# A change to a kernel

A Trainium2 kernel in raw Bass. Each change is traced through the code before it is run; then its result is given, and at the end why.

## The inputs

From the reference program:

~~~python
D_MODEL = 1024
BATCH = 1
SEQ = 2048
DEPTH = 1
DEC_BATCH = 8
DEC_SEQ = 8
PAST_LEN = 8192
PAGE_SIZE = 128
HEAD_DIM = 64
H_A = 8
Q_LORA = 384
KV_LORA = 256
QK_NOPE = 64
QK_ROPE = 32
V_HEAD = 64
H_B = 4
DILATED_PATTERNS = ((128, 1), (512, 4), (2048, 16))
WIN_MAX = 2048
ROT_DIM = HEAD_DIM // 4
H_C = 4
N_MEM = 256
MIX_A = H_A * V_HEAD
MIX_B = H_B * HEAD_DIM
MIX_C = H_C * HEAD_DIM
MIX_WIDTH = MIX_A + MIX_B + MIX_C
ROPE_THETA = 500000.0
EPS = 1e-6
Q_BLOCK = 128
ATT_SCALE = HEAD_DIM ** -0.5
MLA_SCALE = (QK_NOPE + QK_ROPE) ** -0.5
PROJ_SIZES = (Q_LORA, KV_LORA, QK_ROPE, MIX_B, MIX_B, MIX_B, MIX_C, MIX_WIDTH)
D_PROJ = sum(PROJ_SIZES)
SPLIT_POINTS = tuple(int(c) for c in np.cumsum(PROJ_SIZES)[:-1])
kernel_name = 'hymba_mla_dilated_memxattn_decode_step'
_drawn_inputs = setup_inputs
def setup_inputs(seed: int = 0) -> dict:
    key = jax.random.key(seed)
    ks = jax.random.split(key, 21)
    n_pages = PAST_LEN // PAGE_SIZE
    n_used = DEC_BATCH * n_pages
    n_pool = n_used + n_used // 4
    buf_len = min(WIN_MAX, PAST_LEN)
    def normal(k, shape, scale=1.0):
        return jax.random.normal(k, shape, jnp.float32) * scale
    def gain(k, n):
        return 1.0 + normal(k, (DEPTH, n), 0.01)
    page_table = jax.random.permutation(ks[5], n_pool)[:n_used].reshape(DEC_BATCH, n_pages).astype(jnp.int32)
    return {
        'x_prompt': normal(ks[0], (BATCH, SEQ, D_MODEL)),
        'x_sample': normal(ks[1], (DEC_BATCH, DEC_SEQ, D_MODEL)),
        'mem_prompt': normal(ks[2], (BATCH, N_MEM, D_MODEL)),
        'cache_ckv': normal(ks[3], (DEPTH, n_pool, PAGE_SIZE, KV_LORA)),
        'cache_krope': normal(ks[4], (DEPTH, n_pool, PAGE_SIZE, QK_ROPE)),
        'page_table': page_table,
        'cache_win_k': normal(ks[6], (DEPTH, DEC_BATCH, buf_len, H_B, HEAD_DIM)),
        'cache_win_v': normal(ks[7], (DEPTH, DEC_BATCH, buf_len, H_B, HEAD_DIM)),
        'cache_mem_k': normal(ks[8], (DEPTH, DEC_BATCH, N_MEM, H_C, HEAD_DIM)),
        'cache_mem_v': normal(ks[9], (DEPTH, DEC_BATCH, N_MEM, H_C, HEAD_DIM)),
        'norm_in': gain(ks[10], D_MODEL),
        'w_in': normal(ks[11], (DEPTH, D_MODEL, D_PROJ), D_MODEL ** -0.5),
        'q_a_norm': gain(ks[12], Q_LORA),
        'w_uq': normal(ks[13], (DEPTH, Q_LORA, H_A, QK_NOPE + QK_ROPE), Q_LORA ** -0.5),
        'kv_a_norm': gain(ks[14], KV_LORA),
        'w_uk': normal(ks[15], (DEPTH, KV_LORA, H_A, QK_NOPE), KV_LORA ** -0.5),
        'w_uv': normal(ks[16], (DEPTH, KV_LORA, H_A, V_HEAD), KV_LORA ** -0.5),
        'mem_norm': gain(ks[17], D_MODEL),
        'w_mem_kv': normal(ks[18], (DEPTH, D_MODEL, 2 * MIX_C), D_MODEL ** -0.5),
        'w_out': normal(ks[19], (DEPTH, MIX_WIDTH, D_MODEL), MIX_WIDTH ** -0.5),
        'norm_final': 1.0 + normal(ks[20], (D_MODEL,), 0.01),
    }
def setup_inputs(seed=0):
    import zlib
    import numpy as np
    out = dict(_drawn_inputs(seed))
    spreads = {}
    factors = {'cache_ckv': 7.248,
     'cache_krope': 8.0,
     'norm_in': 5.728,
     'q_a_norm': 8.0,
     'kv_a_norm': 5.792,
     'mem_norm': 5.769,
     'norm_final': 5.872}
    for name, (base, spread) in spreads.items():
        noise = np.random.default_rng([zlib.crc32(name.encode()), seed]).standard_normal(out[name].shape)
        drawn = base * np.exp(spread * noise) if base else spread * noise
        out[name] = jnp.asarray(drawn.astype(out[name].dtype))
    for name, factor in factors.items():
        out[name] = (out[name] * factor).astype(out[name].dtype)
    return out
~~~

## The kernel

This version passes the check below. Parts that the changes do not touch are left out, as marked.

~~~python
from collections import namedtuple
from contextlib import ExitStack
import math
import numpy as np
import concourse.bass as bass
from concourse import mybir
F32 = mybir.dt.float32
F32R = mybir.dt.float32r
I32 = mybir.dt.int32
ALU = mybir.AluOpType
ACT = mybir.ActivationFunctionType
AXX = mybir.AxisListType.X
AXY = mybir.AxisListType.XY
P = 128
D = 1024
DK = D // P
SEQ = 2048
NT_PROMPT = SEQ // P
DEC_B, DEC_T = 8, 8
NS = DEC_B * DEC_T
NT = NT_PROMPT + 1
TOK = NT * P
H_A, NOPE, ROPE, VH = 8, 64, 32, 64
QL, KVL = 384, 256
# ... lines 25 to 35 left out
UNIT = 32
# ... lines 37 to 53 left out
class Buffers:
# ... lines 55 to 58 left out
    def sb(self, name, shape, dt=F32, padded=True):
        tensor = self.stack.enter_context(self.nc.sbuf_tensor(f"{self.prefix}_{name}", shape, dt, side=self.side))
        if padded and -(-math.prod(shape[1:]) * 4 // UNIT) % 2:
            self.pad(name)
        return tensor
    def pad(self, name, size=UNIT):
        self.stack.enter_context(self.nc.sbuf_tensor(f"{self.prefix}_pad_{name}", [P, size // 4], F32, side=self.side))
    def ps(self, name, shape):
        return self.stack.enter_context(self.nc.psum_tensor(f"{self.prefix}_{name}", shape, F32))
    def sem(self, name):
        self.sems.append(self.nc.alloc_semaphore(f"{self.prefix}_{name}"))
        return self.sems[-1]
# ... lines 71 to 79 left out
def input_projection(nc, io, in_rms, mkT, mv, x_raw, ident, zero, owner, kept):
    RAW = 3
    with ExitStack() as stack:
# ... lines 83 to 91 left out
        rows = b.sb("rows", [P, 2, D])
# ... lines 93 to 97 left out
        cq, ckv, qc, kr = (feats[:, :, f * P:f * P + n] for f, n in ((FB_CQ, QL), (FB_CKV, KVL), (FB_QC, 256), (FB_KR, ROPE)))
# ... lines 99 to 125 left out
        w_high, w_low, gained, x_first, x_second, consts = (b.sem(n) for n in ("w_high", "w_low", "gained", "x_first", "x_second", "consts"))
# ... lines 127 to 136 left out
        link = Buffers(nc, stack, "link", owner=kept)
# ... lines 138 to 293 left out
        def _(dve):
# ... lines 295 to 305 left out
            def tile(n, k, u, acc_of, ahead=1, between=None):
                links = [0]
                def link(ins):
                    links[0] += 1
                    ins.then_inc(chain, 1)
                    dve.wait_ge(chain, n * CHAIN + links[0])
# ... lines 312 to 332 left out
                for j, (a, t) in enumerate(((x1, c16), (x2, s16), (x2, c16), (x1, s16))):
                    ins = dve.tensor_tensor(rt[:, j, :], a, t, ALU.mult)
# ... lines 335 to 341 left out
                for j, (a, t) in enumerate(((y1, c8), (y2, s8), (y2, c8), (y1, s8))):
                    ins = dve.tensor_tensor(bt[:, j, :, :], a, t, ALU.mult)
# ... lines 344 to 446 left out
class Host:
    CH, CW = 512, 256
    RAW = SEQ + 4 * CW
    KR = 8 * PAGE // P * ROPE
    EARLY = 3
    def __init__(self, b, zero, ident):
        self.buf, self.zero, self.ident = b.sb("buf", [P, self.RAW]), zero, ident
# ... lines 454 to 460 left out
class LatentWeights:
    CH = 512
# ... lines 463 to 479 left out
        self.wv_loaded, self.wk_loaded, self.wq_loaded, self.ckv_loaded, self.cq_loaded = (
            b.sem(n) for n in ("wv_loaded", "wk_loaded", "wq_loaded", "ckv_loaded", "cq_loaded"))
# ... lines 482 to 485 left out
def prompt_windows_and_memory(nc, io, mkT, mv, x_raw, projected, ahead, host, owner):
    REC = 256 + 2 * H_B
    NBUF, NREC, NPROBS, PART = 4, 6, 3, SEQ // 4
    SEGS = ("mem", "d16", "d4", "d1")
    SLOTS = [(seg, w) for seg in SEGS for w in range(NT_PROMPT)]
    NG = len(SLOTS)
# ... lines 492 to 518 left out
    with ExitStack() as stack:
# ... lines 520 to 530 left out
        probs = b.sb("probs", [P, NPROBS, H_B, 2 * P])
# ... lines 532 to 535 left out
        scores = b.ps("scores", [P, 2, 2, H_B // 2, 2 * P])
        turned = b.ps("turned", [P, 2, H_B, 2, HD])
        outs = b.ps("outs", [P, 4, P])
        back = b.ps("back", [P, 512])
        x_first, x_rest, loaded = projected.x_first, b.sem("x_rest"), b.sem("loaded")
        staged, scores_done, masked, exp_done = (b.sem(n) for n in ("staged", "scores_done", "masked", "exp_done"))
# ... lines 542 to 667 left out
        def tensor(pe, product):
# ... lines 669 to 705 left out
            def value(g):
                seg, w = SLOTS[g]
                n, u = blocks_of(g), g % 2
                pe.wait_ge(turned_act, g + 1)
                pe.wait_ge(turned_dve, g + 1)
                if g:
                    wait_out_kept(pe, g - 1)
                if seg != "mem":
                    v = g - NT_PROMPT
                    pe.wait_ge(v_loaded[v % NBUF], 32 * (v // NBUF + 1))
                for k in range(2):
                    for j in range(2 - n, 2):
                        for h in (2 * k, 2 * k + 1):
                            val = mv[:, j, h * HD:(h + 1) * HD] if seg == "mem" else v_tile[:, (g - NT_PROMPT) % NBUF, j, h * HD:(h + 1) * HD]
                            mm = pe.matmul(outs[HD * (h % 2):HD * (h % 2) + HD, k, :], val, probsT[:, u, h, j, :], start=j == 2 - n, stop=j == 1)
                mm.then_inc(out_done, 1)
# ... lines 722 to 823 left out
        rows = H_A * DEC_T
        self.q_lat = b.sb("q_lat", [P, 2, DEC_B, rows])
        self.q_rot = b.sb("q_rot", [P, DEC_B, rows])
        self.nb = b.sb("nb", [P, DEC_B, PAST // (8 * PAGE) + 1], padded=False)
# ... lines 828 to 831 left out
        self.q_loaded = [b.sem(f"q_loaded{i}") for i in range(2)]
# ... lines 833 to 836 left out
class PromptState:
    CH = 512
# ... lines 839 to 854 left out
def prompt_latent_projections(nc, io, prompt, sample, ahead, host, owner):
    CH = 512
# ... lines 857 to 865 left out
    Q = H_A * DEC_T
    by_head = lambda ap: ap.rearrange("p s (h t) -> p h s t", t=DEC_T)
    QK, KK = QL // P, KVL // P
    with ExitStack() as stack:
# ... lines 870 to 898 left out
        q_lat, q_rot, nb, total, acc_new = sample.q_lat, sample.q_rot, sample.nb, sample.total, sample.acc
# ... lines 900 to 903 left out
        ckv_loaded, ckv_high, ckv_low = ahead.ckv_loaded, ahead.ckv_high, ahead.ckv_low
# ... lines 905 to 908 left out
        kr_loaded, kr_high, kr_low = b.sem("kr_loaded"), prompt.kr_high, prompt.kr_low
# ... lines 910 to 1134 left out
        def vector(dve, first):
# ... lines 1136 to 1141 left out
            def link(ins, sem, v):
                ins.then_inc(sem, 1)
                dve.wait_ge(sem, v)
# ... lines 1145 to 1228 left out
def prompt_latent_attention(nc, io, prompt, sample, host, owner):
    QB = 2
    CW = QB * P
    CH = 512
# ... lines 1233 to 1300 left out
    with ExitStack() as stack:
# ... lines 1302 to 1304 left out
        probs = b.sb("probs", [P, 2, 2 * QB, SEQ])
# ... lines 1306 to 1321 left out
        NR = 8 * QB * 2
        LOWS = NR // 2
        lowest = b.sb("lowest", [P, LOWS, SEQ // CH])
        bias = b.sb("bias", [P, NR])
        total = b.sb("total", [P, NR])
        inv = b.sb("inv", [P, NR])
        scores = b.ps("scores", [P, 3, CH])
        turned = b.ps("turned", [P, 2, 2, CH])
        outs = b.ps("outs", [P, CH])
        k_loaded, q_loaded0, q_loaded1 = (b.sem(n) for n in ("k_loaded", "q_loaded0", "q_loaded1"))
        q_loaded = (q_loaded0, q_loaded1)
# ... lines 1333 to 1335 left out
        scores_done, masked, biased, exp_done = (b.sem(n) for n in ("scores_done", "masked", "biased", "exp_done"))
        ring_done, turned_act, turned_dve, pv_done, out_kept, inverted = (
# ... lines 1338 to 1422 left out
        def gpsimd(pool, given_back):
# ... lines 1424 to 1459 left out
            ckv_rows = io["cache_ckv"].rearrange("n (r m) c -> (n r) (m c)", m=8 * PAGE // P)
            kr_rows = io["cache_kr"].rearrange("n (r m) d -> (n r) (m d)", m=8 * PAGE // P)
# ... lines 1462 to 1470 left out
        def tensor(pe):
            def score(k):
# ... lines 1473 to 1486 left out
                kh, kl, kr = k_hi[m % 2][:, cols], k_lo[m % 2][:, cols], kr_parts[:, cols]
                parts = ((nh, kh), (rh, kr), (nh, kl), (nl, kh), (rl, kr))
                for a, (lhs, rhs) in enumerate(parts):
                    for s in range(2):
                        at = 2 * k + s
# ... lines 1492 to 1501 left out
            def turn(u, p):
# ... lines 1503 to 1506 left out
                for kb in range(2):
                    at = 2 * p + kb
# ... lines 1509 to 1520 left out
            def value(u, p):
                m, i = UNITS[u]
                g, r = pair_at[u, p], ring_at["turn", u, p]
                pe.wait_ge(turned_act, turns_until(r + 1))
                pe.wait_ge(turned_dve, r + 1)
                if p == 0 and u:
                    pe.wait_ge(out_kept, u)
                for kb in range(2):
                    at = 2 * p + kb
                    q0 = max(0, at - QB * i) * P
                    for s in range(2):
                        mm = pe.matmul(outs[64 * s:64 * s + 64, q0:CW], val[:, at, 2 * m + s, :],
                                       turned_into[g % RING][:, kb, s * CW + q0:(s + 1) * CW], start=at == 0, stop=at == 2 * PAIRS[u] - 1)
                mm.then_inc(pv_done, 1)
# ... lines 1535 to 1554 left out
        def scalar(act):
            def exponentials(u, j, s):
                at, w = ((u * QB + j) * 2 + s) % NR, s * QB + j
# ... lines 1558 to 1597 left out
        def vector(dve):
            def keep_scores(n):
                u, j, c, s = SCORES[n]
                i = UNITS[u][1]
                at, w, wide = ((u * QB + j) * 2 + s) % NR, s * QB + j, width(u, j, c)
# ... lines 1603 to 1648 left out
class LateWeights:
    PAGES_AHEAD = 5
    def __init__(self, b, host):
        self.ckv = b.sb("ckv", [P, self.PAGES_AHEAD - 1, 8, KVL])
        self.slots = [host.page.rearrange("p (m c) -> p m c", c=KVL)] + [self.ckv[:, i, :, :] for i in range(self.PAGES_AHEAD - 1)]
# ... lines 1654 to 1658 left out
        self.junk, self.y, self.rows = spare[:, D:], self.raw[0], self.pairs[1]
# ... lines 1660 to 1665 left out
        self.sample_mix = self.junk[0:NS, 0:MIX_A]
# ... lines 1667 to 1669 left out
def sample_attention(nc, io, sample, late, host, pages_ahead, stack, memory, owner):
    GK = 8 * PAGE
    NG = PAST // GK
    NP = DEC_B * NG
# ... lines 1674 to 1680 stand in the diff
    MEM = slice(Q + W, Q + 2 * W)
    M = GK // P
    HALF = M // 2
    PG = GK // PAGE
    CB = KVL // UNIT
    LAST = DEC_B - 1
    LEFT = LAST * PER_SAMPLE
    RIDES = {3: 0, 6: 1, 9: 2, 13: 3, 16: 4, 19: 5, 23: 6, 26: 7}
    MERGED = [[s for s in (2 * k, 2 * k + 1) if s < LAST] for k in range(4)]
    new = slice(SEQ, SEQ + NS)
    X_AT, MIX_AT, OUT_AT = 0, 2, 3
    TAIL = (4, 5, 4, 3, 4, 5, 7)
    b = Buffers(nc, stack, "dec", memory=memory, owner=owner)
# ... lines 1694 to 1705 stand in the diff
    swap = b.sb("swap", [P, P])
# ... lines 1707 to 1738 stand in the diff
    outs = b.ps("outs", [P, 512])
    by_block = p_turned[:].rearrange("p h (j q) -> p h j q", q=Q)
# ... lines 1741 to 1751 stand in the diff
    fin_link, fin_exp, swapped, merged, extra_read, last_swapped, last_merged, lat_kept, out_done, out_kept = (
        b.sem(n) for n in ("fin_link", "fin_exp", "swapped", "merged", "extra_read", "last_swapped", "last_merged", "lat_kept", "out_done", "out_kept"))
    win_k_loaded, win_v_loaded = b.sem("win_k_loaded"), b.sem("win_v_loaded")
    win_consts, ways_set, ways_loaded, ways_link, ways_log, q_zero, q_made = (
# ... lines 1756 to 1767 stand in the diff
    def sync(sp, output):
        feat = io["featT"].rearrange("(f p) t -> p f t", p=P)
# ... lines 1770 to 1775 left out
        def load_window(s):
# ... lines 1777 to 1785 left out
            load_rows(v_rows, "win_v", s, win_v_loaded)
# ... lines 1787 to 1791 left out
        sp.wait_ge(ways_set, 3)
        for dst, name in ((ways, "win_mult"), (ways_mask, "win_mask")):
# ... lines 1794 to 1800 stand in the diff
        sp.dma_start(late.gain[:], io["in_gain"]).then_inc(late.gate_loaded[0], 16)
        load_window(0)
        for s in range(1, DEC_B):
            load_window(s)
            if s + 1 < DEC_B:
                sp.wait_ge(scores_done, PER_SAMPLE * s)
                sample.load_queries(sp, io, s + 1)
        sp.wait_ge(win_turned, 8 * DEC_B)
        sp.wait_ge(win_acc, 2 * DEC_B)
        sp.wait_ge(win_exp_done, 2 * DEC_B)
        sp.dma_start(moved, acc_win[Q:Q + W, 0, :, :]).then_inc(win_moved, 16)
        sp.wait_ge(pv_done, NP - 6)
        sp.dma_start(late.x, io["xT"].rearrange("(k p) t -> p k t", p=P)[:, :, 0:P]).then_inc(late.x_loaded, 16)
        for i in range(4):
            sp.wait_ge(pv_done, NP - 5 + i)
            sp.dma_start(late.pairs[i], io["w_gate"][2 * i * P:(2 * i + 2) * P, :].rearrange("(k p) n -> p k n", p=P)).then_inc(late.gate_loaded[i], 16)
            if i == X_AT:
# ... lines 1818 to 1823 stand in the diff
                output.load_merged(sp)
# ... lines 1825 to 1833 left out
    def gpsimd(pool):
        ckv_rows = io["cache_ckv"].rearrange("n (r m) c -> (n r) (m c)", m=M)
        kr_rows = io["cache_kr"].rearrange("n (r m) d -> (n r) (m d)", m=M)
        def load_page(l):
            u = l % AHEAD
# ... lines 1839 to 1859 stand in the diff
        pool.wait_ge(scores_done, NPAIR - 1)
# ... lines 1861 to 1871 left out
        for h in range(H_B):
            rows, cols = slice(MEM.start + h * DEC_T, MEM.start + (h + 1) * DEC_T), slice(h * HD, (h + 1) * HD)
            pool.dma_start(mix[:, :, MIX_A + 256 + h * HD:MIX_A + 256 + (h + 1) * HD], acc_win[rows, 1, :, cols]).then_inc(win_stored, 16)
        pool.wait_ge(win_dve, DEC_B)
        for h in range(H_B):
            rows, cols = slice(h * DEC_T, (h + 1) * DEC_T), slice(h * HD, (h + 1) * HD)
            pool.dma_start(mix[:, :, MIX_A + h * HD:MIX_A + (h + 1) * HD], acc_win[rows, 0, :, cols]).then_inc(win_stored, 16)
    def lanes_of(k, c, r):
        tiles = REST_TILES if k else WIN_TILES
        return (restT if k else winT)[:, c, r * tiles * Q:(r + 1) * tiles * Q].rearrange("p (m k) -> p m k", k=Q)
# ... lines 1882 to 1898 stand in the diff
                        out = scores[h * Q:(h + 1) * Q, g, 0:2 * P]
                        if k < CB:
                            lhs = q_quad[lanes, s % 2, k, :]
                            rhs = turned[n % 2][lanes, :, h * HALF:(h + 1) * HALF, k * UNIT:(k + 1) * UNIT]
                            out = out.rearrange("q (i m t) -> q i m t", i=2, t=UNIT)
                        else:
                            lhs = q_rot[lanes, s, :]
# ... lines 1906 to 1912 stand in the diff
                pe.wait_ge(pT_kept, n)
            if rider_before(n) is not None:
                pe.wait_ge(win_pT_kept, 2 * rider_before(n) + 2)
            for j in range(M):
# ... lines 1917 to 1935 stand in the diff
                pe.wait_ge(win_kept_act, 4 * s + 2)
                pe.wait_ge(win_kept_dve, 4 * s + 2)
            else:
                pe.wait_ge(win_k_loaded, K_LOADS * (s + 1))
            for c in range(2):
                for m in range(tiles):
                    for r in range(2):
                        lanes = slice(r * Q, (r + 1) * Q)
                        mm = pe.transpose(scores[:, 2 * c + r, m * Q:(m + 1) * Q], k_rows[lanes, first + m, c * P:(c + 1) * P], ident[lanes, lanes])
# ... lines 1945 to 1970 left out
        def turn_rows_probs(n, s, k):
            pe.wait_ge(win_exp_done, 2 * s + k + 1)
            if k:
                pe.wait_ge(win_pT_kept, 2 * s + 1)
            else:
                pe.wait_ge(pT_kept, n)
            for j in range(REST_TILES if k else HALF):
                for h in range(2):
                    mm = pe.transpose(by_block[:, h, j, :], probs_win[h * Q:(h + 1) * Q, j, :], ident[h * Q:(h + 1) * Q, h * Q:(h + 1) * Q])
            if k:
                mm = pe.transpose(by_block[0:DEC_T, 0, 2, :], probs_win[0:Q, 2, 0:DEC_T], ident[0:Q, 0:Q])
            mm.then_inc(win_p_done, 1)
        def value_rows(n, s, k):
            pe.wait_ge(win_pT_kept, 2 * s + k + 1)
            if k:
                pe.wait_ge(win_v_loaded, V_LOADS * (s + 1))
                for j in range(2):
                    pe.matmul(side[0:Q, 0:KVL], pT_win[:, 1, j, 0:Q], v_rows[:, WIN_TILES + j, :], start=j == 0, stop=False)
                    pe.matmul(side[Q:, 0:KVL], pT_win[:, 1, j, Q:], mem_v[:, j, :], start=j == 0, stop=j == 1)
                mm = pe.matmul(side[0:Q, 0:KVL], pT_win[0:DEC_T, 1, 2, 0:Q], v_new[:], start=False, stop=True)
            else:
                pe.wait_ge(acc_done, n)
                pe.wait_ge(win_v_loaded, V_LOADS * (s + 1))
                for j in range(HALF):
                    for h in range(2):
                        mm = pe.matmul(outs[h * Q:(h + 1) * Q, 0:KVL], pT_win[:, 0, j, h * Q:(h + 1) * Q], v_rows[:, h * HALF + j, :],
                                       start=j == 0, stop=j == HALF - 1)
            mm.then_inc(win_valued, 1)
        def swap_stats(some):
            pe.matmul(extra_stats[:, 0, some], swap[:], nb[:, some, PER_SAMPLE], start=True, stop=True)
# ... lines 2001 to 2005 left out
        def merges(k):
            pe.wait_ge(fin_link, PAST_LINKS)
            pe.wait_ge(extra_read, 2 * k + 1)
            for j, s in enumerate(MERGED[k]):
                mm = merge(s, j)
# ... lines 2011 to 2045 stand in the diff
        swap_stats(slice(LAST, DEC_B)).then_inc(last_swapped, 1)
        for k in range(1, TAIL[0]):
            output.first_gates(pe, k)
        pe.wait_ge(fin_link, 2 * PAST_LINKS)
        merge(LAST, 1).then_inc(last_merged, 1)
# ... lines 2051 to 2059 stand in the diff
    def turned_of(k, c, r):
        return scores[:, 2 * c + r, 0:(REST_TILES if k else WIN_TILES) * Q].rearrange("p (m k) -> p m k", k=Q)
    def scalar(act, output):
        def keep_keys(s, k):
            for c in range(2):
# ... lines 2065 to 2067 left out
                act.activation(lanes_of(k, c, 0), turned_of(k, c, 0), ACT.Copy).then_inc(win_kept_act, 1)
        def keep_probs(n):
            act.wait_ge(p_done, n + 1)
            if n:
                act.wait_ge(pv_done, 2 * n)
            act.activation(pT[:].rearrange("p h j q -> p h (j q)"), p_turned[:], ACT.Copy).then_inc(pT_kept, 1)
# ... lines 2074 to 2084 stand in the diff
            act.activation(row, row, ACT.Exp, bias=nb_win[:, k, s:s + 1], scale=ATT_SCALE, accum_out=total_win[:, k, s:s + 1]).then_inc(win_exp_done, 1)
        def keep_rows_probs(s, k):
# ... lines 2087 to 2089 left out
            act.activation(pT_win[:, k, :, :].rearrange("p j (h q) -> p h j q", h=2), by_block[:, :, 0:HALF, :], ACT.Copy).then_inc(win_pT_kept, 1)
        def scale_rows(some):
            act.wait_ge(win_link, WIN_LINKS)
            for s in some:
                act.activation(acc_win[0:W, 0, s, 0:KVL], acc_win[0:W, 0, s, 0:KVL], ACT.Copy, scale=w_win[:, 0, s:s + 1]).then_inc(win_act, 1)
                act.activation(acc_win[MEM, 1, s, 0:KVL], acc_win[MEM, 1, s, 0:KVL], ACT.Copy, scale=mem_inv[MEM, s:s + 1]).then_inc(mem_scaled, 1)
        for n in range(NPAIR):
            s = rider_before(n)
# ... lines 2098 to 2103 stand in the diff
            if n == LEFT + 2:
                act.wait_ge(fin_link, 3)
# ... lines 2106 to 2112 stand in the diff
                keep_keys(RIDES[n], 0)
                keep_keys(RIDES[n], 1)
            if n == 1:
                act.wait_ge(ways_link, 1)
                act.activation(ways, ways, ACT.Ln).then_inc(ways_log, 1)
            if n == LEFT + 1:
                scale_rows(range(0, 4))
            if n == LEFT + 2:
                scale_rows(range(4, 8))
        for k in range(1, TAIL[2]):
            output.first_high(act, k)
        act.wait_ge(fin_link, PAST_LINKS + 3)
        act.activation(fall[:, :, LAST], fall[:, :, LAST], ACT.Exp, scale=-1.0).then_inc(fin_exp, 1)
        output.first_table(act)
        for k in range(TAIL[2], DK):
            output.first_high(act, k)
    def vector(dve, output):
        def link(ins, sem, v):
            ins.then_inc(sem, 1)
            dve.wait_ge(sem, v)
# ... lines 2133 to 2140 stand in the diff
                if l >= 4:
                    dve.wait_ge(scores_done, l // 2 - 1)
            if k < 2:
                some = slice(k * HALF, (k + 1) * HALF)
                dve.transpose(turned[l // 2 % 2][:, l % 2, some, :].rearrange("p m c -> p (m c)"), page_at(l)[:, some, :].rearrange("p m c -> p (m c)")).then_inc(k_turned, 1)
            else:
                dve.transpose(krT[:, l // 2 % 2, l % 2, :], kr[:, l % AHEAD, :] if l >= EARLY else host.pages_kr[l]).then_inc(k_turned, 1)
        def maxima(n):
            s, g = divmod(n, PER_SAMPLE)
            u = n % 2
            dve.wait_ge(scores_done, n + 1)
            link(dve.tensor_reduce(gmax[:, u:u + 1], scores[:, :, 0:2 * P], AXY, ALU.max), max_done, n + 1)
            dve.tensor_scalar(nb[:, s, g + 1:g + 2], gmax[:, u:u + 1], -MLA_SCALE, nb[:, s, g:g + 1], ALU.mult, ALU.min).then_inc(biased, 1)
        def maxima_of_rows(s, k):
            dve.wait_ge(win_scored, 2 * s + k + 1)
            if s or k:
                dve.wait_ge(win_p_done, 2 * s + k)
            lo, hi = (512, WAYS) if k else (0, 512)
            link(dve.tensor_tensor_reduce(probs_win[:].rearrange("p j k -> p (j k)")[:, 0:hi - lo], side[:, 0:hi - lo], ways_mask[:, lo:hi],
                                          1.0, LOWEST, ALU.add, ALU.max, gmax_win[:, k:k + 1]), win_max, 2 * s + k + 1)
            dve.tensor_scalar(nb_win[:, k, s:s + 1], gmax_win[:, k:k + 1], -ATT_SCALE, None, ALU.mult).then_inc(win_biased, 1)
        def keep_keys(s, k):
            for c in range(2):
                dve.wait_ge(win_turned, 8 * s + 4 * k + 2 * c + 2)
                if s:
                    dve.wait_ge(win_scored, 2 * s - 1 + k)
                dve.tensor_copy(lanes_of(k, c, 1), turned_of(k, c, 1)).then_inc(win_kept_dve, 1)
# ... lines 2168 to 2174 stand in the diff
            dve.scalar_tensor_tensor(acc[:, s, :], acc[:, s, :], shrink[:, n:n + 1], outs[:, 0:KVL], ALU.mult, ALU.add).then_inc(acc_done, 1)
        def accumulate_rows(s, k):
            dve.wait_ge(win_valued, 2 * s + k + 1)
            dve.tensor_copy(acc_win[:, k, s, 0:KVL], (side if k else outs)[:, 0:KVL]).then_inc(win_acc, 1)
        def window_queries():
            dve.wait_ge(q_zero, 1)
            dve.wait_ge(win_consts, 64)
            for at, src in ((0, qbT), (W, qcT)):
                for c in range(2):
                    dve.tensor_tensor(q_side[:, c, :, at:at + W].rearrange("p s (h t) -> p s h t", t=DEC_T),
# ... lines 2185 to 2200 left out
        def keep_merged(k):
            dve.wait_ge(merged, k + 1)
            for c in range(2):
                keep_latent(c, MERGED[k], 0).then_inc(extra_read, 1)
        def past_falls(some, across, k):
# ... lines 2206 to 2208 left out
            at = k * PAST_LINKS
# ... lines 2210 to 2212 left out
        def past_shares(some, across, k):
            at = k * PAST_LINKS
# ... lines 2215 to 2223 left out
        def window_falls():
            dve.wait_ge(win_moved, 16)
            dve.wait_ge(win_acc, 2 * DEC_B)
            first, second, rest = nb_win[0:W, 0, :], moved[:, :, KVL], nb_win[0:W, 1, :]
            link(dve.tensor_tensor(low_win[:], first, second, ALU.min), win_link, 1)
            link(dve.tensor_tensor(low_win[:], low_win[:], rest, ALU.min), win_link, 2)
            for k, ap in enumerate((first, second, rest)):
                dve.tensor_tensor(w_win[:, k, :], ap, low_win[:], ALU.subtract).then_inc(win_link, 1)
        def window_shares():
# ... lines 2233 to 2238 left out
            link(dve.reciprocal(den_win[:], den_win[:]), win_link, 11)
            dve.tensor_tensor(w_win[:], w_win[:], den_win[:].rearrange("q (o s) -> q o s", o=1).broadcast_to([W, 3, DEC_B]), ALU.mult).then_inc(win_link, 1)
            dve.reciprocal(mem_inv[MEM, :], total_win[MEM, 1, :]).then_inc(win_link, 1)
        def combine(s):
            mine = acc_win[0:W, 0, s, 0:KVL]
            dve.wait_ge(win_link, 13)
            dve.wait_ge(win_act, s + 1)
            link(dve.scalar_tensor_tensor(mine, moved[:, s, 0:KVL], w_win[:, 1, s:s + 1], mine, ALU.mult, ALU.add), win_link, 14 + s)
            dve.scalar_tensor_tensor(mine, acc_win[0:W, 1, s, 0:KVL], w_win[:, 2, s:s + 1], mine, ALU.mult, ALU.add).then_inc(win_dve, 1)
        for l in range(2):
            for k in range(3):
                turn_keys(l, k)
        for n in range(NPAIR):
            s = rider_before(n)
# ... lines 2253 to 2274 stand in the diff
            elif n:
                accumulate(n - 1)
            if n == 1:
# ... lines 2278 to 2294 stand in the diff
            if n in RIDES:
                keep_keys(RIDES[n], 0)
                accumulate(n)
                keep_keys(RIDES[n], 1)
        keep_merged(3)
        for k in range(1, TAIL[3]):
            output.first_low(dve, k)
        accumulate(NPAIR - 1)
# ... lines 2303 to 2319 left out
def output_projection(nc, io, in_rms, late, host, samples, stack, owner):
# ... lines 2321 to 2327 left out
    x_raw, junk, out, rows = late.x, late.junk, late.y, late.rows
# ... lines 2329 to 2338 left out
    LAST = NT - 1
# ... lines 2340 to 2344 left out
    consts, w_high, w_low = b.sem("consts"), b.sem("w_high"), b.sem("w_low")
# ... lines 2346 to 2350 left out
        b.sem(n) for n in ("gate_done", "silu_done", "gated_done", "blocks_turned", "mixed_loaded", "high_done", "low_done", "y_done"))
    summed, squared, meansq, root, inverted, normed, stored, out_free = (
        b.sem(n) for n in ("summed", "squared", "meansq", "root", "inverted", "normed", "stored", "out_free"))
    biased, last_stored, first_turned = b.sem("biased"), b.sem("last_stored"), b.sem("first_turned")
# ... lines 2355 to 2383 left out
        rows = io["w_out"].rearrange(split_feature, q=4, f=UNIT)[k]
# ... lines 2385 to 2664 left out
def program(nc, io):
    with ExitStack() as stack:
# ... lines 2667 to 2671 left out
        with ExitStack() as memory_stack:
# ... lines 2673 to 2681 left out
            sample = SampleState(Buffers(nc, sample_stack, "sample", side="right", owner=keep))
# ... lines 2683 to 2717 left out
        late = LateWeights(Buffers(nc, stack.enter_context(ExitStack()), "late", owner=keep), host)
# ... lines 2719 to 2747 left out
def window_multiplicity():
    rows = [16 * (16 * g + p % 16) + p // 16 for g in range(6) for p in range(P)] + list(range(1536, WIN + DEC_T))
    mult = np.zeros((DEC_T, len(rows)), np.float32)
    at = {r: j for j, r in enumerate(rows)}
# ... lines 2752 to 2774 left out
OUTS = {"y_out": (TOK, D), "ckv_out": (TOK, KVL), "kr_out": (TOK, ROPE), "wk_out": (TOK, 256), "wv_out": (TOK, 256),
        "mk_out": (NMEM, 256), "mv_out": (NMEM, 256)}
def kernel(x_prompt, x_sample, mem_prompt, cache_ckv, cache_krope, page_table, cache_win_k, cache_win_v,
# ... lines 2778 to 2804 left out
    arrays, io = {}, {}
# ... lines 2806 to 2808 left out
        io[name] = nc.dram_tensor(f"in_{name}", a.shape, mybir.dt.from_np(a.dtype), kind="ExternalInput").ap()
    for name, shape in OUTS.items():
        io[name] = nc.dram_tensor(name, shape, F32, kind="ExternalOutput").ap()
    for name, shape in SCRATCH.items():
        io[name] = nc.dram_tensor(name, shape, F32).ap()
    program(nc, io)
    res = run_bass_kernel_spmd(nc, [arrays], core_ids=[0]).results[0]
    y, ckv, kr, wk, wv, mk, mvo = (np.asarray(res[n]) for n in OUTS)
# ... lines 2817 to 2823 left out
~~~

## The check

Each version is built for the chip and then run in the instruction-level simulator with its race detector on. The run must end, and the outputs must be finite and agree with the reference within bounds. A version can fail by a data race, a semaphore race, a deadlock, NaN or inf, wrong values, a read of memory that it has not written, or a refusal by the build. The simulator fills memory that was never written with NaN and refuses most reads of bytes that still belong to an earlier tile.

## Change 1, to the kernel above

~~~diff
--- before.py
+++ after.py
@@ -1674,7 +1674,7 @@
     NPAIR, PER_SAMPLE = NP // 2, NG // 2
     Q = H_A * DEC_T
     W = H_B * DEC_T
-    AHEAD = 7
+    AHEAD = 8
     SPARSE, WIN_TILES, REST_TILES = 6, 8, 2
     REST = REST_TILES * P + DEC_T
     WAYS = WIN_TILES * P // 2 + REST
@@ -1694,12 +1694,13 @@
     rows_of = sample.rows_of
     ident = host.ident
     ident2 = b.sb("ident2", [P, Q])
-    w_v = b.sb("w_v", [P, H_A * 2, VH])
+    w_v = [sample.q_rot[:], sample.q_lat[:].rearrange("p r s q -> p (r s) q")[:, 0:H_A, :]]
     shared = b.sb("shared", [P, DEC_B, Q])
     latT = b.sb("latT", [P, 2, H_A, NS])
+    pT = b.sb("pT", [P, 2, M, Q])
     keysT = b.sb("keysT", [P, 2, M, KVL])
     turned = [late.turned, keysT[:]]
-    more = b.sb("more", [P, 2, M, KVL])
+    acc_win = b.sb("acc_win", [P, 2, DEC_B, KVL + 2])
     gmax, gmax_win = b.sb("gmax", [P, 2]), b.sb("gmax_win", [P, 2])
     shrink = b.sb("shrink", [P, NPAIR])
     part = b.sb("part", [P, NPAIR])
@@ -1707,32 +1708,31 @@
     other = b.sb("other", [P, 2, DEC_B])
     low, den, share = (b.sb(n, [P, DEC_B]) for n in ("low", "den", "share"))
     fall, z = (b.sb(n, [P, 2, DEC_B]) for n in ("fall", "z"))
-    acc_win = b.sb("acc_win", [P, 2, DEC_B, KVL + 2])
-    kr = b.sb("kr", [P, AHEAD, M * ROPE])
-    krT = b.sb("krT", [P, 2, 2, M * ROPE])
+    more = b.sb("more", [P, 3, M, KVL])
     qbT, kbT, qcT = (b.sb(n, [P, 2, NS]) for n in ("qbT", "kbT", "qcT"))
     own_head = b.sb("own_head", [P, 2 * H_B])
     low_win, den_win = b.sb("low_win", [W, DEC_B]), b.sb("den_win", [W, DEC_B])
     w_win, z_win = b.sb("w_win", [W, 3, DEC_B]), b.sb("z_win", [W, 3, DEC_B])
     mem_inv = b.sb("mem_inv", [P, DEC_B])
     k_rows = b.sb("k_rows", [P, WIN_TILES + REST_TILES, KVL])
+    v_rows = b.sb("v_rows", [P, WIN_TILES + REST_TILES, KVL])
     mem_kT = b.sb("mem_kT", [P, 2, NMEM])
     mem_v = b.sb("mem_v", [P, 2, KVL])
     v_new = b.sb("v_new", [DEC_T, KVL])
+    restT = b.sb("restT", [P, 2, REST_TILES * P])
+    winT = b.sb("winT", [P, 2, GK])
+    kr = b.sb("kr", [P, AHEAD, M * ROPE])
+    krT = b.sb("krT", [P, 2, 2, M * ROPE])
     pT_win = b.sb("pT_win", [P, 2, HALF, P])
-    restT = b.sb("restT", [P, 2, REST_TILES * P])
     probs_win = b.sb("probs_win", [P, HALF, P])
-    winT = b.sb("winT", [P, 2, GK])
     probs = b.sb("probs", [P, M, P])
-    v_rows = b.sb("v_rows", [P, WIN_TILES + REST_TILES, KVL])
-    pT = b.sb("pT", [P, 2, M, Q])
-    q_side = b.sb("q_side", [P, 2, DEC_B, Q])
     ways_mask = b.sb("ways_mask", [P, WAYS])
+    q_side = host.buf[:, SEQ:SEQ + 2 * DEC_B * Q].rearrange("p (c s q) -> p c s q", c=2, q=Q)
     ways = winT[:].rearrange("p c n -> p (c n)")[:, 0:WAYS]
     moved = k_rows[0:W, :, :].rearrange("p g c -> p (g c)")[:, 0:DEC_B * (KVL + 2)].rearrange("p (s c) -> p s c", c=KVL + 2)
     nb_win, total_win = acc_win[:, :, :, KVL], acc_win[:, :, :, KVL + 1]
     q_quad, q_rot, nb, total, acc = sample.q_quad, sample.q_rot, sample.nb, sample.total, sample.acc
-    slots = [more[:, 1, :, :], late.slots[4]] + late.slots[0:4] + [more[:, 0, :, :]]
+    slots = [more[:, 2, :, :], late.slots[4]] + late.slots[0:4] + [more[:, 0, :, :], more[:, 1, :, :]]
     scores = b.ps("scores", [P, 4, 512])
     p_turned = b.ps("p_turned", [P, 2, 512])
     side = b.ps("side", [P, 512])
@@ -1741,11 +1741,10 @@
     extra = side[:, 0:256]
     extra_stats = extra[:, 0:2 * DEC_B].rearrange("p (k s) -> p k s", s=DEC_B)
     consts = b.sem("consts")
-    ckv_loaded = [b.sem(f"ckv_loaded{i}") for i in range(AHEAD)]
-    kr_loaded = [b.sem(f"kr_loaded{i}") for i in range(AHEAD)]
+    page_loaded = [b.sem(f"page_loaded{i}") for i in range(AHEAD)]
     q_loaded = sample.q_loaded
-    k_turned, scores_done, max_done, biased, exp_done, p_done, pT_kept, pv_done, acc_done = (
-        b.sem(n) for n in ("k_turned", "scores_done", "max_done", "biased", "exp_done", "p_done", "pT_kept", "pv_done", "acc_done"))
+    k_turned, scores_done, max_done, biased, exp_done, shrunk, p_done, pT_kept, pv_done, acc_done = (
+        b.sem(n) for n in ("k_turned", "scores_done", "max_done", "biased", "exp_done", "shrunk", "p_done", "pT_kept", "pv_done", "acc_done"))
     win_turned, win_kept_act, win_kept_dve, win_scored, win_max, win_biased, win_exp_done, win_p_done, win_pT_kept, win_valued, win_acc = (
         b.sem(n) for n in ("win_turned", "win_kept_act", "win_kept_dve", "win_scored", "win_max", "win_biased", "win_exp_done", "win_p_done",
                            "win_pT_kept", "win_valued", "win_acc"))
@@ -1756,12 +1755,12 @@
         b.sem(n) for n in ("win_consts", "ways_set", "ways_loaded", "ways_link", "ways_log", "q_zero", "q_made"))
     win_moved, win_link, win_exp, win_act, mem_scaled, win_dve, win_stored = (
         b.sem(n) for n in ("win_moved", "win_link", "win_exp", "win_act", "mem_scaled", "win_dve", "win_stored"))
-    CONSTS, EARLY = 5, host.EARLY
+    CONSTS, EARLY = 4, host.EARLY
     def page_at(l):
         if l == 0:
             return late.slots[0]
         return pages_ahead[:, l - 1, :].rearrange("p (m c) -> p m c", c=KVL) if l < EARLY else slots[l % AHEAD]
-    loads_of = lambda l: 16 * (l // AHEAD + (1 if l % AHEAD >= EARLY else 0))
+    loads_of = lambda l: 32 * (l // AHEAD + (1 if l % AHEAD >= EARLY else 0))
     PAST_LINKS, WIN_LINKS = 9, 13
     K_LOADS, V_LOADS = (DEC_T + 2) * 16, (DEC_T + 3) * 16
     rider_before = lambda n: RIDES.get(n - 1)
@@ -1794,7 +1793,6 @@
             sp.dma_start(dst[0:W, 0:512], io[name][:, 0:512]).then_inc(ways_loaded, 16)
             sp.dma_start(dst[Q:Q + W, 0:512], io[name][:, 512:1024]).then_inc(ways_loaded, 16)
             sp.dma_start(dst[0:W, 512:], io[name][:, 1024:]).then_inc(ways_loaded, 16)
-        sp.dma_start(w_v[:], io["w_uv"].rearrange("h (k p) n -> p (h k) n", p=P)).then_inc(consts, 16)
         for h in range(2):
             sp.dma_start(ident2[h * Q:(h + 1) * Q, :], io["ident"][h * Q:(h + 1) * Q, h * Q:(h + 1) * Q]).then_inc(consts, 16)
             sp.dma_start(swap[h * Q:(h + 1) * Q, :], io["ident"][(1 - h) * Q:(2 - h) * Q, :]).then_inc(consts, 16)
@@ -1818,6 +1816,8 @@
                 output.load_second(sp)
             if i == OUT_AT:
                 sp.wait_ge(scores_done, NPAIR)
+                for k in range(2):
+                    sp.dma_start(w_v[k], io["w_uv"][:, k * P:(k + 1) * P, :].rearrange("h p n -> p h n")).then_inc(consts, 16)
                 for k in range(4):
                     output.load_out(sp, k)
             if i == MIX_AT:
@@ -1839,21 +1839,22 @@
             if l >= AHEAD + EARLY:
                 pool.wait_ge(k_turned, 3 * (l - AHEAD) + 3)
             rows = bass.IndirectOffsetOnAxis(ap=rows_of[:, l:l + 1], axis=0)
-            pool.indirect_dma_start(kr[:, u, :], None, kr_rows, rows).then_inc(kr_loaded[u], 16)
+            pool.indirect_dma_start(kr[:, u, :], None, kr_rows, rows).then_inc(page_loaded[u], 16)
             if l >= AHEAD + EARLY:
                 pool.wait_ge(pv_done, l - AHEAD + 1)
             elif l == AHEAD + EARLY - 1:
                 pool.wait_ge(pv_done, 1)
-            pool.indirect_dma_start(slots[u].rearrange("p m c -> p (m c)"), None, ckv_rows, rows).then_inc(ckv_loaded[u], 16)
-        for l in range(EARLY, AHEAD):
+            pool.indirect_dma_start(slots[u].rearrange("p m c -> p (m c)"), None, ckv_rows, rows).then_inc(page_loaded[u], 16)
+        for l in range(EARLY, AHEAD + 2):
             load_page(l)
         pool.memset(ways, 1.0).then_inc(ways_set, 1)
         pool.memset(ways_mask[:], 0.0).then_inc(ways_set, 1)
-        pool.memset(q_side[:], 0.0).then_inc(q_zero, 1)
+        pool.wait_ge(k_turned, 3 * EARLY)
+        pool.memset(q_side, 0.0).then_inc(q_zero, 1)
         pool.wait_ge(ways_set, 2)
         pool.wait_ge(q_zero, 1)
         pool.memset(ways_mask[Q:, WAYS - DEC_T:], NEG).then_inc(ways_set, 1)
-        for l in range(AHEAD, NP):
+        for l in range(AHEAD + 2, NP):
             load_page(l)
         mix = io["mix"][new, :].rearrange("(b t) c -> t b c", t=DEC_T)
         pool.wait_ge(late.x_loaded, 16)
@@ -1882,17 +1883,11 @@
     def keys_of(k, c):
         return (restT if k else winT)[:, c, :].rearrange("p (r m k) -> p m r k", r=2, k=Q)
     def tensor(pe, output):
-        def score(n):
+        def score(n, lo, hi):
             s = n // PER_SAMPLE
-            if n:
-                pe.wait_ge(exp_done, n)
-            if n % PER_SAMPLE == 0:
-                pe.wait_ge(q_loaded[s % 2], 64 * (s // 2 + 1))
-            if rider_before(n) is not None:
-                pe.wait_ge(win_kept_act, 4 * rider_before(n) + 4)
-                pe.wait_ge(win_kept_dve, 4 * rider_before(n) + 4)
-            pe.wait_ge(k_turned, 6 * n + 6)
-            for k in range(CB + 1):
+            if lo == 0:
+                wait_for_keys(n, s)
+            for k in range(lo, hi):
                 for h in range(2):
                     for g in range(4):
                         lanes = slice(UNIT * g, UNIT * g + UNIT)
@@ -1906,7 +1901,17 @@
                             rhs = krT[lanes, n % 2, :, h * P:(h + 1) * P]
                             out = out.rearrange("q (i t) -> q i t", i=2)
                         mm = pe.matmul(out, lhs, rhs, start=k == 0, stop=k == CB)
-            mm.then_inc(scores_done, 1)
+            if hi == CB + 1:
+                mm.then_inc(scores_done, 1)
+        def wait_for_keys(n, s):
+            if n:
+                pe.wait_ge(exp_done, n)
+            if n % PER_SAMPLE == 0:
+                pe.wait_ge(q_loaded[s % 2], 64 * (s // 2 + 1))
+            if rider_before(n) is not None:
+                pe.wait_ge(win_kept_act, 4 * rider_before(n) + 4)
+                pe.wait_ge(win_kept_dve, 4 * rider_before(n) + 4)
+            pe.wait_ge(k_turned, 6 * n + 6)
         def turn_probs(n):
             pe.wait_ge(exp_done, n + 1)
             if n:
@@ -1917,19 +1922,20 @@
                 for h in range(2):
                     mm = pe.transpose(by_block[:, h, j, :], probs[h * Q:(h + 1) * Q, j, :], ident[h * Q:(h + 1) * Q, h * Q:(h + 1) * Q])
             mm.then_inc(p_done, 1)
-        def value(n):
-            pe.wait_ge(pT_kept, n + 1)
-            if n:
-                pe.wait_ge(acc_done, n)
-            if rider_before(n) is not None:
-                pe.wait_ge(win_acc, 2 * rider_before(n) + 1)
-            for i in range(2):
-                rows = page_at(2 * n + i)
-                for j in range(HALF):
-                    for h in range(2):
-                        mm = pe.matmul(outs[h * Q:(h + 1) * Q, 0:KVL], pT[:, h, i * HALF + j, :], rows[:, h * HALF + j, :],
-                                       start=i == 0 and j == 0, stop=i == 1 and j == HALF - 1)
-                mm.then_inc(pv_done, 1)
+        def value(n, lo, hi):
+            if lo == 0:
+                pe.wait_ge(pT_kept, n + 1)
+                if n:
+                    pe.wait_ge(acc_done, n)
+                if rider_before(n) is not None:
+                    pe.wait_ge(win_acc, 2 * rider_before(n) + 1)
+            for at in range(lo, hi):
+                i, j = divmod(at, HALF)
+                for h in range(2):
+                    mm = pe.matmul(outs[h * Q:(h + 1) * Q, 0:KVL], pT[:, h, at, :], page_at(2 * n + i)[:, h * HALF + j, :],
+                                   start=at == 0, stop=at == M - 1)
+                if j == HALF - 1:
+                    mm.then_inc(pv_done, 1)
         def turn_rows(s, k):
             first, tiles = (WIN_TILES, REST_TILES) if k else (0, WIN_TILES)
             if k:
@@ -2011,35 +2017,38 @@
             mm.then_inc(merged, 1)
         for n in range(NPAIR):
             s = rider_before(n)
+            score(n, 0, 4)
             if n == NPAIR - 1:
                 merges(0)
-            score(n)
             if s is not None:
                 turn_rows_probs(n, s, 0)
                 score_rows(s, 1)
+            elif n:
+                value(n - 1, 0, 3)
+            score(n, 4, CB + 1)
+            if s is not None:
                 value_rows(n, s, 0)
                 turn_rows_probs(n, s, 1)
             elif n:
-                if n == NPAIR - 1:
-                    merges(1)
-                value(n - 1)
+                value(n - 1, 3, M)
             if n == LEFT + 1:
                 pe.wait_ge(consts, 16 * CONSTS)
                 pe.wait_ge(acc_done, LEFT)
                 pe.wait_ge(win_acc, 2 * DEC_B)
                 swap_stats(slice(0, LAST)).then_inc(swapped, 1)
             if n == NPAIR - 1:
-                merges(2)
+                merges(1)
             turn_probs(n)
             if s is not None:
                 value_rows(n, s, 1)
             if n in RIDES:
                 turn_rows(RIDES[n], 0)
-                value(n)
+                value(n, 0, M)
                 turn_rows(RIDES[n], 1)
                 score_rows(RIDES[n], 0)
+        merges(2)
+        value(NPAIR - 1, 0, M)
         merges(3)
-        value(NPAIR - 1)
         output.first_gates(pe, 0)
         pe.wait_ge(acc_done, NPAIR)
         pe.wait_ge(extra_read, 9)
@@ -2051,9 +2060,10 @@
         for k in range(TAIL[0], TAIL[1]):
             output.first_gates(pe, k)
         pe.wait_ge(lat_kept, 2)
+        pe.wait_ge(consts, 16 * CONSTS + 32)
         for h in range(H_A):
             for c in range(2):
-                mm = pe.matmul(outs[0:NS, h * VH:(h + 1) * VH], latT[:, c, h, :], w_v[:, h * 2 + c, :], start=c == 0, stop=c == 1)
+                mm = pe.matmul(outs[0:NS, h * VH:(h + 1) * VH], latT[:, c, h, :], w_v[c][:, h, :], start=c == 0, stop=c == 1)
         mm.then_inc(out_done, 1)
         for k in range(TAIL[1], DK):
             output.first_gates(pe, k)
@@ -2074,11 +2084,11 @@
         def exponentials(n):
             s, g = divmod(n, PER_SAMPLE)
             act.wait_ge(biased, n + 1)
-            act.activation(shrink[:, n:n + 1], nb[:, s, g:g + 1], ACT.Exp, bias=nb[:, s, g + 1:g + 2], scale=-1.0)
             if n:
                 act.wait_ge(p_done, n)
             act.activation(probs[:].rearrange("p j (r k) -> p r j k", r=4), scores[:, :, 0:2 * P].rearrange("p r (j k) -> p r j k", k=UNIT), ACT.Exp,
                            bias=nb[:, s, g + 1:g + 2], scale=MLA_SCALE, accum_out=part[:, n:n + 1]).then_inc(exp_done, 1)
+            act.activation(shrink[:, n:n + 1], nb[:, s, g:g + 1], ACT.Exp, bias=nb[:, s, g + 1:g + 2], scale=-1.0).then_inc(shrunk, 1)
         def exponentials_of_rows(s, k):
             act.wait_ge(win_biased, 2 * s + k + 1)
             row = probs_win[:].rearrange("p j k -> p (j k)")[:, 0:REST if k else 512]
@@ -2098,6 +2108,7 @@
             if s is not None:
                 exponentials_of_rows(s, 0)
                 keep_rows_probs(s, 0)
+                exponentials_of_rows(s, 1)
             if n == LEFT + 1:
                 act.wait_ge(win_link, 5)
                 act.activation(w_win[:], w_win[:], ACT.Exp, scale=-1.0).then_inc(win_exp, 1)
@@ -2106,7 +2117,6 @@
                 act.activation(fall[:, :, 0:LAST], fall[:, :, 0:LAST], ACT.Exp, scale=-1.0).then_inc(fin_exp, 1)
             exponentials(n)
             if s is not None:
-                exponentials_of_rows(s, 1)
                 keep_rows_probs(s, 1)
             keep_probs(n)
             if n in RIDES:
@@ -2133,8 +2143,7 @@
         def turn_keys(l, k):
             if k == 0:
                 if l >= EARLY:
-                    dve.wait_ge(ckv_loaded[l % AHEAD], loads_of(l))
-                    dve.wait_ge(kr_loaded[l % AHEAD], loads_of(l))
+                    dve.wait_ge(page_loaded[l % AHEAD], loads_of(l))
                 else:
                     dve.wait_ge(host.pages_loaded[l], 16)
                     dve.wait_ge(host.pages_kr_loaded[l], 16)
@@ -2168,7 +2177,7 @@
         def accumulate(n):
             s = n // PER_SAMPLE
             dve.wait_ge(pv_done, 2 * n + 2)
-            dve.wait_ge(exp_done, n + 1)
+            dve.wait_ge(shrunk, n + 1)
             if n:
                 dve.wait_ge(acc_done, n)
             dve.scalar_tensor_tensor(total[:, s:s + 1], total[:, s:s + 1], shrink[:, n:n + 1], part[:, n:n + 1], ALU.mult, ALU.add)
@@ -2253,22 +2262,24 @@
             ahead = n + 1 < NPAIR
             if s is not None:
                 maxima_of_rows(s, 0)
+            if n == 0:
+                maxima(n)
             if ahead:
                 for k in range(3):
                     turn_keys(2 * n + 2, k)
-                if s is None:
-                    turn_keys(2 * n + 3, 0)
-            else:
-                keep_merged(0)
-            maxima(n)
-            if not ahead:
-                keep_merged(1)
-            if s is not None:
                 turn_keys(2 * n + 3, 0)
-                maxima_of_rows(s, 1)
-            if ahead:
+                if s is not None:
+                    maxima_of_rows(s, 1)
                 turn_keys(2 * n + 3, 1)
                 turn_keys(2 * n + 3, 2)
+            else:
+                for at in range(0, 4):
+                    combine(at)
+                keep_merged(0)
+            if n == LEFT + 1:
+                window_falls()
+            if n:
+                maxima(n)
             if s is not None:
                 accumulate_rows(s, 0)
                 accumulate_rows(s, 1)
@@ -2278,17 +2289,14 @@
                 window_queries()
             if n == 2:
                 window_mask()
-            if n == LEFT:
-                window_falls()
             if n == LEFT + 1:
                 keep_other()
                 past_falls(slice(0, LAST), other, 0)
                 window_shares()
             if n == LEFT + 2:
                 past_shares(slice(0, LAST), other, 0)
-                for at in range(0, 4):
-                    combine(at)
             if n == LEFT + 3:
+                keep_merged(1)
                 keep_merged(2)
                 for at in range(4, 8):
                     combine(at)
~~~

### Trace

1. The hunks in order.
   - `AHEAD` 7→8.
   - `w_v` becomes views of `sample.q_rot` and `sample.q_lat`. `pT`, `acc_win`, `kr`, `krT`, `winT`, `restT`, `v_rows` move in allocation order. `more` grows to 3 pages. `q_side` becomes `host.buf[:, SEQ:SEQ+1024]`. `slots` has 8 entries.
   - `ckv_loaded`/`kr_loaded` merge into `page_loaded`; `shrunk` is new; `CONSTS` 5→4; `loads_of` counts by 32.
   - SP: the `w_v` load moves behind `scores_done` NPAIR.
   - Pool: pages 3..9 load first, then the memsets, `q_side` behind `k_turned` 9.
   - PE: `score` and `value` are split and interleaved; the merges move; `consts + 32` is awaited before `w_v`.
   - ACT: `shrink` follows the big Exp; `exponentials_of_rows(s, 1)` moves before `exponentials(n)`.
   - DVE: both next pages turn before `maxima(n)`; `window_falls`, `combine(0..3)` and `keep_merged` move.

2. Page slots. NG=8, NP=64, NPAIR=32, M=8, HALF=4, CB=8. Pages 0–2 come from `late.slots[0]` and `pages_ahead`. Page 3 → u=3, `late.slots[1]`; 6 → `more[0]`; 7 → `more[1]`; 8 → u=0, `more[2]`; 9 → u=1, `late.slots[4]`; 10 → u=2, `late.slots[0]`, which holds page 0. Page 10 equals `AHEAD + EARLY - 1`, so `pool.wait_ge(pv_done, 1)` guards it. Page 11 waits `k_turned` 12 and `pv_done` 4, so page 3 is read out. Pages 8 and 9 take slots with no earlier page in them, so the absence of a wait is sound.

3. Do the tail overwrites still fit? SP loads `late.x` at `pv_done` 58 and `pairs[i]` at 59+i. Under 7 slots, pages 57..61 sat in late 4,0,1,2,3. Under 8 slots 57%8=1 gives late 4, and 58..61 give late 0..3. The last owners are identical, and 62 and 63 land in `more[0]` and `more[1]`. The thresholds therefore still match.

4. `page_loaded`. l=3: 32·(0+1)=32; l=8: 32·1; l=11: 32·2=64; l=63: 32·(7+1)=256. Two DMAs of 16 share a semaphore: can a partial sum satisfy the wait? 32 needs every increment of both, and the next page on that slot is issued only after `k_turned` for the previous occupant, which DVE raises after its own wait. No foreign increment can fill the count.

5. `q_side` in `host.buf`. 2·8·64=1024 columns from SEQ, and `RAW = SEQ + 4 * CW` ends exactly there. The early rope pages (3·256 columns) apparently live here; they are read by `turn_keys(l, 2)` for l<3, and `k_turned` 9 covers pages 0..2 in order. `window_queries` waits `q_zero`. Dtype is F32. The exact views of `Host` are left out.
   Does this wait hang? `k_turned` 9 needs DVE n=0: `maxima(0)` needs `scores_done` 1, needing pages 0,1 and `q_loaded[0]`. SP blocks on `ways_set` 3, which now depends on that; SP's loop loads only queries 2 and up after it, so queries 0 and 1 do not stand behind it. Page 3 is already issued by Pool. No cycle.

6. `w_v`. Views `[P, 8, 64]` each; `"h p n -> p h n"` of `[8,128,64]` matches. `q_rot` has its last reader in `score(31)`; SP waits `scores_done` NPAIR. Query loads from `q_lat`, if any, precede those scores through `q_loaded`. The `consts` 64 wait at n=29 comes before score 31 on PE, so the two late DMAs cannot meet it; 96 is awaited before the matmuls. SP reaches them at `pv_done` 62, which PE raises earlier.

7. PE split. `score(n,0,4)` opens groups in the four `scores` banks; between the halves PE writes `outs` (`value(n-1,0,3)`), `p_turned`, or `side`. The Trainium skill's PSUM page says a `first_mm` clears bits only over its own bank × quadrants, so the open sums survive. `value` over `at` 0..2 then 3..7 keeps start at 0, stop at 7, and increments `pv_done` at 3 and 7: two per pair, as before.

8. Waits of the first, a middle and a rider trip. n=0: score, `maxima(0)`, then pages 2 and 3 turn. n=10: DVE turns 22 and 23 first; `scores_done` ≥10 is past; page 23 needs `pv_done` 16, long raised. `value(9,0,3)` needs `acc_done` 9, done in DVE trip 9 after `maxima(9)`.
   n=4, s=0: DVE `maxima_of_rows(0,0)` → ACT rows Exp → PE `turn_rows_probs(…,0)` and `score_rows(0,1)` → DVE `maxima_of_rows(0,1)` → ACT `exponentials_of_rows(0,1)`. DVE reaches that before `maxima(4)`, matching the ACT move. `value_rows(…,0)` needs `acc_done` 4, given by `accumulate(3)` in the ride. `keep_rows_probs(0,1)` comes after `exponentials(4)`, which depends on `score(4,4,9)`, which does not need it. No cycle.

9. `shrunk`. `accumulate(n)` reads `part` and `shrink`. Is `part` still ordered without `exp_done`? `pv_done` 2n+2 follows `pT_kept` n+1, `p_done`, and `exp_done` n+1, so it is. `shrink` has its own increment. `nb` columns are not rewritten after their own `maxima`.

10. The end. `window_falls` at n=29 stands before `maxima(29)`; it needs `win_acc` 16 (trip 28) and `win_moved`, which SP issues from those. ACT waits `win_link` 5 before `exponentials(29)`: 2 links plus 3. `combine(0..3)` at n=31 waits `win_act` 1..4 from ACT trip 29; its links 14..17 stay before 18..21.
    Merges: `merges(0)` waits `extra_read` 1 and `fin_link` 9 (`past_shares`, trip 30). DVE `keep_merged(0)` → 3; PE `score(31,4,9)`, `value(30)` and `merges(1)` follow; DVE `maxima(31)`, `accumulate(30)` (`pv_done` 62), `keep_merged(1)` → 5; PE `turn_probs(31)`, `merges(2)`; `keep_merged(2)` → 7; PE `value(31)` needs `acc_done` 31, already given; `merges(3)`; `keep_merged(3)` → 9. Every read of `side` is closed before its next write.

11. Space. Removed: `w_v` 4096 B and `q_side` 4096 B. Added: `more` 8192 B and `kr` 1024 B. Net +1024 B per partition, with 5 fewer semaphores. The total cannot be formed, since many allocations are left out. The new address order against the earlier stage's memory is tied to left-out lines of `Buffers`.

12. Weighing. No cycle, unordered pair or wrong index appeared. The riskiest new access is `q_side` over the early rope pages, closed by `pool.wait_ge(k_turned, 3 * EARLY)`; next is `w_v` over the queries, closed by `scores_done` NPAIR. The residue is the 1 KiB of growth and the re-laid addresses. The forecast is that the version passes.

Verdict before the run: it passes the check (chance of passing: 77 in 100).

### Result

The version passed the check. It also gave the right result on a Trainium2 chip.

## Why change 1 passed

A near version failed with a data race:

~~~text
PsumBankConflict: PSUM bank conflict (core 0): PE WRITE(dec_scores) and the earlier Activation READ(dec_scores) both use PSUM bank 0, partitions 0-31, and nothing orders them: the earlier instruction is Activation instruction #924 and engine PE is only synchronized with Activation instructions through #922.
Prior Instruction I-22000 : ACT Activation out=[dt.float32@dec_probs_set:[[1024, 128], [32, 4], [128, 8], [1, 32]], dt.float32@dec_part_set:[[32, 128], [1, 1]]] in=[dt.float32@dec_scores_set:[[2048, 128], [512, 4], [1, 256]], dt.float32@sample_nb_set+1:[[72, 128], [1, 1]], 0.10206207261596575, 0] func=ActivationFunctionType.Exp  update:S[dec_exp_done]++1
[cut]
~~~

From that version to this one (the hunks that bear on the fault; 18 others are left out):

~~~diff
--- before.py
+++ after.py
@@ -1891,5 +1892,5 @@
                     for g in range(4):
                         lanes = slice(UNIT * g, UNIT * g + UNIT)
-                        out = scores[h * Q:(h + 1) * Q, g, n % 2 * 2 * P:(n % 2 + 1) * 2 * P]
+                        out = scores[h * Q:(h + 1) * Q, g, 0:2 * P]
                         if k < CB:
                             lhs = q_quad[lanes, s % 2, k, :]
@@ -1904,6 +1905,6 @@
                 mm.then_inc(scores_done, 1)
         def wait_for_keys(n, s):
-            if n >= 2:
-                pe.wait_ge(exp_done, n - 1)
+            if n:
+                pe.wait_ge(exp_done, n)
             if n % PER_SAMPLE == 0:
                 pe.wait_ge(q_loaded[s % 2], 64 * (s // 2 + 1))
@@ -2091,9 +2085,9 @@
             s, g = divmod(n, PER_SAMPLE)
             act.wait_ge(biased, n + 1)
-            act.activation(shrink[:, n:n + 1], nb[:, s, g:g + 1], ACT.Exp, bias=nb[:, s, g + 1:g + 2], scale=-1.0)
             if n:
                 act.wait_ge(p_done, n)
-            act.activation(probs[:].rearrange("p j (r k) -> p r j k", r=4), scores[:, :, n % 2 * 2 * P:(n % 2 + 1) * 2 * P].rearrange("p r (j k) -> p r j k", k=UNIT), ACT.Exp,
+            act.activation(probs[:].rearrange("p j (r k) -> p r j k", r=4), scores[:, :, 0:2 * P].rearrange("p r (j k) -> p r j k", k=UNIT), ACT.Exp,
                            bias=nb[:, s, g + 1:g + 2], scale=MLA_SCALE, accum_out=part[:, n:n + 1]).then_inc(exp_done, 1)
+            act.activation(shrink[:, n:n + 1], nb[:, s, g:g + 1], ACT.Exp, bias=nb[:, s, g + 1:g + 2], scale=-1.0).then_inc(shrunk, 1)
         def exponentials_of_rows(s, k):
             act.wait_ge(win_biased, 2 * s + k + 1)
@@ -2168,5 +2159,5 @@
             u = n % 2
             dve.wait_ge(scores_done, n + 1)
-            link(dve.tensor_reduce(gmax[:, u:u + 1], scores[:, :, u * 2 * P:(u + 1) * 2 * P], AXY, ALU.max), max_done, n + 1)
+            link(dve.tensor_reduce(gmax[:, u:u + 1], scores[:, :, 0:2 * P], AXY, ALU.max), max_done, n + 1)
             dve.tensor_scalar(nb[:, s, g + 1:g + 2], gmax[:, u:u + 1], -MLA_SCALE, nb[:, s, g:g + 1], ALU.mult, ALU.min).then_inc(biased, 1)
         def maxima_of_rows(s, k):
~~~

The place that could most easily break is the four `scores` banks, written by PE while ACT may still read them. `scores` is `[P, 4, 512]` in F32, so each `g` fills one 2 KiB bank. Here `score` and the Exp both use columns `0:2 * P`, and `wait_for_keys` runs `pe.wait_ge(exp_done, n)` before the first part of `score(n, lo, hi)`. The Exp of pair n-1 has therefore finished reading, and that Exp itself follows DVE's maximum through `biased`.

The near version put alternate pairs in the two 256-column halves of the same banks and waited only for `exp_done, n - 1`, and that only from n = 2 on. PE could then write one half while ACT read the other. Its message names the Exp reading `dec_scores` (#924), a PE write to `dec_scores` in bank 0, and synchronization only through #922. The PE instruction is not named; likely it is a matmul of the next pair's `score`.

The Trainium skill's PSUM page gives the rule: two engines in one bank and quadrant collide even at different columns, so half-banks are no double buffer. This version also passed on a chip; the near version's chip run is not shown.

The trace in hindsight. No one step decided it: steps 2 to 10 found no fault, but none tested `exp_done` before `score`, the ordering that the near version broke.

Step 8 is false: "`value(9,0,3)` needs `acc_done` 9". `RIDES` has 9, so n=10 is a rider trip without that call; `value(9, 0, M)` runs in trip 9. "DVE turns 22 and 23 first" also fails, as `maxima_of_rows(2, 0)` precedes. Step 10's "(trip 28)" is false: `RIDES[26]` is 7, so `win_acc` reaches 16 in trip 27.

Step 5 guessed where the rope pages and queries 0 and 1 load; steps 10 and 11 lean on left-out `side` writers and `Buffers`. The pass settles the space and the address order.

To carry over. When a change splits or re-pipelines matmuls into PSUM that another engine reads, check that the wait before the first write covers that engine's last read of the whole bank, not just of the columns rewritten.
